# A change to a kernel

A Trainium2 kernel in Tile. Each change is traced through the code before it is run; then its result is given, and at the end why.

## The inputs

From the reference program:

~~~python
D_MODEL = 1024
BATCH = 1
SEQ = 512
DEPTH = 2
HEAD_DIM = 64
HGRN_WIDTH = D_MODEL // 4
HGRN_HEADS = HGRN_WIDTH // HEAD_DIM
HGRN_CHUNK = 64
FOURIER_WIDTH = D_MODEL // 4
FOURIER_GROUPS = FOURIER_WIDTH // HEAD_DIM
ATTN_WIDTH = D_MODEL // 2
ATTN_HEADS = ATTN_WIDTH // HEAD_DIM
MIX_WIDTH = HGRN_WIDTH + FOURIER_WIDTH + ATTN_WIDTH
DILATED_PATTERNS = ((128, 1), (512, 4), (2048, 16))
ROPE_THETA = 10000.0
D_FF = 4 * D_MODEL
RMS_EPS = 1e-6
NEG_BIG = -1e30
IN_SPLITS = (HGRN_WIDTH, HGRN_WIDTH, HGRN_WIDTH, HGRN_WIDTH, HGRN_WIDTH, FOURIER_WIDTH, ATTN_WIDTH, ATTN_WIDTH, ATTN_WIDTH)
IN_WIDTH = sum(IN_SPLITS)
SPLIT_POINTS = [sum(IN_SPLITS[:i + 1]) for i in range(len(IN_SPLITS) - 1)]
kernel_name = "hybrid_hgrn2_fnet_dilated_attn_encoder"
_drawn_inputs = setup_inputs
def setup_inputs(seed: int = 0) -> dict:
    key = jax.random.key(seed)
    ks = jax.random.split(key, 10)
    f32 = jnp.float32
    x = jax.random.normal(ks[0], (BATCH, SEQ, D_MODEL), f32)
    positions = jnp.broadcast_to(jnp.arange(SEQ, dtype=jnp.int32)[None, :], (BATCH, SEQ))
    attn_norm_w = 1.0 + 0.02 * jax.random.normal(ks[1], (DEPTH, D_MODEL), f32)
    w_in = jax.random.normal(ks[2], (DEPTH, D_MODEL, IN_WIDTH), f32) * D_MODEL ** -0.5
    hgrn_lower_bounds = 0.5 * jax.random.normal(ks[3], (DEPTH, 2, HGRN_WIDTH), f32)
    w_out = jax.random.normal(ks[4], (DEPTH, MIX_WIDTH, D_MODEL), f32) * MIX_WIDTH ** -0.5
    mlp_norm_w = 1.0 + 0.02 * jax.random.normal(ks[5], (DEPTH, D_MODEL), f32)
    w_up = jax.random.normal(ks[6], (DEPTH, D_MODEL, D_FF), f32) * D_MODEL ** -0.5
    w_down = jax.random.normal(ks[7], (DEPTH, D_FF, D_MODEL), f32) * D_FF ** -0.5
    final_norm_w = 1.0 + 0.02 * jax.random.normal(ks[8], (D_MODEL,), f32)
    return {"x": x, "positions": positions, "attn_norm_w": attn_norm_w, "w_in": w_in,
            "hgrn_lower_bounds": hgrn_lower_bounds, "w_out": w_out, "mlp_norm_w": mlp_norm_w,
            "w_up": w_up, "w_down": w_down, "final_norm_w": final_norm_w}
def setup_inputs(seed=0):
    import zlib
    import numpy as np
    out = dict(_drawn_inputs(seed))
    spreads = {}
    factors = {'attn_norm_w': 3.82, 'hgrn_lower_bounds': 5.764, 'final_norm_w': 2.994}
    for name, (base, spread) in spreads.items():
        noise = np.random.default_rng([zlib.crc32(name.encode()), seed]).standard_normal(out[name].shape)
        drawn = base * np.exp(spread * noise) if base else spread * noise
        out[name] = __import__('jax').numpy.asarray(drawn.astype(out[name].dtype))
    for name, factor in factors.items():
        out[name] = (out[name] * factor).astype(out[name].dtype)
    return out
~~~

## The kernel

This version passes the check below. Parts that the changes do not touch are left out, as marked.

~~~python
import math
from contextlib import ExitStack
import numpy as np
import concourse.bacc as bacc
import concourse.bass as bass
import concourse.tile as tile
from concourse import mybir
from concourse.bass_utils import run_bass_kernel_spmd
F32 = mybir.dt.float32
FR = mybir.dt.float32r
I32 = mybir.dt.int32
U8 = mybir.dt.uint8
AF = mybir.ActivationFunctionType
OP = mybir.AluOpType
PSUM = bass.MemoryType.PSUM
DRAM = bass.MemoryType.DRAM
D = 1024
S = 512
DEPTH = 2
DFF = 4096
P = 128
KT = D // P
EPS = 1e-6
NEG = -1e30
MAGIC = 12582912.0
NLEV = 5
COLD = 258
LN = (3.0, 3.5, 8.0)
LH = (5.0, 2.5, 2.0, 3.0, 1.0, 2.5)
LA = (5.0, 3.0, 0.8, 1.6)
LM = 2.0
HP = 400
DEEP = 2
START = "dqk{}1"
QUANT = 4
MANUAL = {mybir.EngineType.PE}
BUFS = {"gh": 9, "gm": 8, "ga": 10, "kl": 2, "th": 3, "tq": 3, "ta": 3, "rs": 6, "fss": 4, "ast": 3, "hw": 2,
        "wraw": 3, "wh": 2, "wl": 2, "xh": 1, "xl": 1, "rb": 1, "rr": 1, "pre": 2}
PBUFS = {"mm": 3, "sc": 2, "tr": 2, "pv": 1}
def _split12(a):
    a = np.asarray(a, np.float64)
    m, e = np.frexp(a)
    h = np.ldexp(np.rint(m * 4096.0), e - 12)
    l = (a - h).astype(np.float32).astype(np.float64)
    m, e = np.frexp(l)
    l = np.ldexp(np.rint(m * 4096.0), e - 12)
    return h.astype(np.float32), l.astype(np.float32)
def _constants():
    c = {}
    cf = np.zeros((P, 132), np.float32)
    cf[:, :128] = np.eye(P)
    cf[:, 128] = 1.0 / D
    cf[:64, 129] = 1.0 / 64
    cf[64:, 130] = 1.0 / 64
    inv = (10000.0 ** (-np.arange(0, 64, 2) / 64)).astype(np.float32)
    cf[:, 131] = np.tile(inv, 4)
    c["c_misc"] = cf
    u = np.arange(896)[None, :] - 384
    p = np.arange(P)[:, None]
    d = np.abs(u - p)
    cnt = (d <= 64).astype(int) + ((d % 4 == 0) & (d <= 256)) + (d % 16 == 0)
    lnc = np.full((P, 896), NEG, np.float32)
    lnc[cnt > 0] = np.log(cnt[cnt > 0].astype(np.float64)).astype(np.float32)
    c["c_lnc"] = lnc
    sel = np.zeros((P, 4, P), np.float32)
    for ch in range(4):
        for f in range(32):
            sel[32 * ch + f, ch, f::32] = 1.0
    c["c_sel"] = sel
    m = np.zeros((P, NLEV, 32), np.float32)
    s = (np.arange(P) % 32)[:, None]
    t = np.arange(32)[None, :]
    for lv in range(NLEV):
        b = 1 << lv
        m[:, lv] = (s // (2 * b) == t // (2 * b)) & (s // b != t // b)
    c["c_mask"] = m
    k = np.arange(64)
    ang = 2 * np.pi * (np.outer(k, k) % 64) / 64
    d1 = np.zeros((P, 2, P))
    for g in range(2):
        d1[64 * g:64 * g + 64, 0, 64 * g:64 * g + 64] = np.cos(ang) / 8.0
        d1[64 * g:64 * g + 64, 1, 64 * g:64 * g + 64] = np.sin(ang) / 8.0
    c["c_d1"] = np.stack(_split12(d1))
    tt = np.arange(S)
    sidx = np.arange(COLD)
    ang = 2 * np.pi * (np.outer(tt, sidx) % S) / S
    c2 = np.stack([np.cos(ang), np.sin(ang)]) / math.sqrt(S)
    c2 = c2.reshape(2, 4, P, COLD).transpose(0, 2, 1, 3)
    h, l = _split12(c2)
    c["c_d2"] = np.ascontiguousarray(np.stack([h[0], l[0], h[1], l[1]]).reshape(4, P, 4 * COLD))
    return c
def _inv2pi_parts():
    num = 159154943091895335768883763372514362034459645740456448747667344058896797634226535
    den = 10 ** len(str(num))
    out, tot = [], 0
    for sh in (14, 12, 12, 12, 12):
        num <<= sh
        q = num // den
        num -= q * den
        tot += sh
        out.append(float(q) * 2.0 ** (-tot))
    return out
class Trunk:
    def __init__(self, ctx, tc, t):
        self.tc, self.nc, self.t = tc, tc.nc, t
        pool = lambda name, bufs, **kw: ctx.enter_context(tc.tile_pool(name=name, bufs=bufs, **kw))
        self.cp = pool("cp", 1)
        self.ps = pool("ps", 1, space=PSUM)
        self.dr = pool("dr", 2, space=DRAM)
        self.clk = 0.0
        self.evt = {}
        self.wlist = self.weight_order()
        self.wnext = []
        self.fresh = []
        with tc.manual_schedule(engines=MANUAL):
            self.run()
    def mm(self, out, a, b, **kw):
        n = 1
        for d in out.shape[1:]:
            n *= d
        rate = 2400.0 if b.dtype == FR else 600.0 * 128.0 / max(32, out.shape[0])
        self.clk += max(n / rate, 0.026)
        self.nc.tensor.matmul(out, a, b, **kw)
    def tp(self, out, a, ident):
        self.clk += 0.107
        self.nc.tensor.transpose(out, a, ident)
    def weave(self, streams):
        live = [[g, 0.0] for g in streams]
        while live:
            while self.fresh:
                live.insert(0, [self.fresh.pop(), 0.0])
            times = [self.evt.get(w, 1e9) if isinstance(w, str) else w for _, w in live]
            i = next((i for i, w in enumerate(times) if w <= self.clk), None)
            if i is None:
                i = min(range(len(live)), key=lambda j: times[j])
                assert times[i] < 1e9, [w for _, w in live]
                self.clk = times[i]
            try:
                live[i][1] = next(live[i][0])
            except StopIteration:
                live.pop(i)
    def psum(self, tag, name):
        return self.ps.tile([P, 512], F32, tag=tag, name=name, bufs=PBUFS[tag])
    def buf(self, tag, shape, name, dt=F32):
        return self.cp.tile(shape, dt, tag=tag, name=name, bufs=BUFS[tag])
    def xk(self, k):
        return self.x[k // 2][:, k % 2, :]
    def setup(self):
        nc, cp, t = self.nc, self.cp, self.t
        self.one = cp.tile([P, 1], F32, name="one")
        nc.vector.memset(self.one, 1.0)
        self.preload(AF.Exp, self.one)
        self.nw = cp.tile([P, 2, DEPTH, KT], F32, name="nw")
        nc.sync.dma_start(self.nw, t["nw"])
        lbp = cp.tile([P, DEPTH, 4], F32, name="lbp")
        nc.sync.dma_start(lbp, t["lb"])
        self.lower_bounds(lbp)
        self.new_x("in")
        for k in range(KT):
            nc.sync.dma_start(self.xk(k), t["x"][:, k, :])
            if k == 0:
                self.prefetch()
        self.misc = cp.tile([P, 132], F32, name="misc")
        nc.sync.dma_start(self.misc, t["c_misc"])
        self.ident = self.misc[:, 0:128]
    def preload(self, func, src):
        nc = self.nc
        self.nc.scalar.activation(self.buf("pre", [P, 1], f"pre{len(self.wlist)}_{func.name}"), src, func)
    def setup_mixers(self):
        nc, cp, t = self.nc, self.cp, self.t
        self.lnc = cp.tile([P, 896], F32, name="lnc")
        self.mask = cp.tile([P, NLEV, 32], U8, name="mask")
        pos_i = self.buf("tq", [P, P], "pos_i", I32)
        for c in range(4):
            nc.sync.dma_start(pos_i[32 * c:32 * c + 32], t["pos"][c:c + 1, :].to_broadcast([32, P]))
        mf = self.buf("tq", [P, NLEV, 32], "mask_f")
        nc.sync.dma_start(mf, t["c_mask"])
        sel = self.buf("ga", [P, 4, P], "sel")
        nc.sync.dma_start(sel, t["c_sel"])
        nc.sync.dma_start(self.lnc, t["c_lnc"])
        nc.vector.tensor_copy(self.mask, mf)
        self.rope_args = (pos_i, sel)
    def new_x(self, name):
        self.x = [self.buf("gh", [P, 2, S], f"x_{name}{i}") for i in range(KT // 2)]
    def lower_bounds(self, lbp):
        nc, cp = self.nc, self.cp
        m = cp.tile([P, 4], F32, name="lbm")
        e = cp.tile([P, DEPTH, 4], F32, name="lbe")
        r = cp.tile([P, 4], F32, name="lbr")
        self.lb = cp.tile([P, DEPTH, 4], F32, name="lbv")
        self.oml = cp.tile([P, DEPTH, 4], F32, name="oml")
        nc.vector.tensor_tensor(m, lbp[:, 0], lbp[:, 1], op=OP.max)
        nc.vector.tensor_tensor(e, lbp, m[:, None, :].to_broadcast([P, DEPTH, 4]), op=OP.subtract)
        nc.scalar.activation(e, e, AF.Exp)
        nc.vector.tensor_tensor(r, e[:, 0], e[:, 1], op=OP.add)
        nc.vector.reciprocal(r, r)
        nc.vector.tensor_tensor(e, e, r[:, None, :].to_broadcast([P, DEPTH, 4]), op=OP.mult)
        nc.vector.tensor_tensor(self.lb[:, 0], e[:, 0], e[:, 0], op=OP.subtract)
        nc.vector.tensor_tensor(self.lb[:, 1], e[:, 0], e[:, 1], op=OP.add)
        nc.vector.tensor_tensor(self.lb[:, 1], self.lb[:, 1], e[:, 0], op=OP.subtract)
        nc.vector.tensor_scalar(self.oml, self.lb, -1.0, 1.0, op0=OP.mult, op1=OP.add)
    def rope_tables(self, pos_i, sel):
        nc, cp = self.nc, self.cp
        v = nc.vector
        tl = self.buf("ga", [P, 8, P], "rope_t")
        ang, acc, prod, rnd, a2 = (tl[:, i, :] for i in range(5))
        trig = tl[:, 5:7, :]
        a1 = self.buf("ga", [P, P], "rope_a1", FR)
        v.tensor_copy(ang, pos_i)
        v.tensor_scalar(ang, ang, self.misc[:, 131:132], None, op0=OP.mult)
        v.tensor_copy(a1, ang)
        a1 = a1.bitcast(F32)
        v.tensor_tensor(a2, ang, a1, op=OP.subtract)
        c = _inv2pi_parts()
        v.tensor_scalar(acc, a1, c[4], None, op0=OP.mult)
        for a, k in ((a2, 3), (a1, 3), (a2, 2)):
            v.scalar_tensor_tensor(acc, a, c[k], acc, op0=OP.mult, op1=OP.add)
        for a, k in ((a1, 2), (a2, 1), (a1, 1), (a2, 0), (a1, 0)):
            v.tensor_scalar(prod, a, c[k], None, op0=OP.mult)
            v.tensor_scalar(rnd, prod, MAGIC, MAGIC, op0=OP.add, op1=OP.subtract)
            v.tensor_tensor(prod, prod, rnd, op=OP.subtract)
            v.tensor_tensor(acc, acc, prod, op=OP.add)
        rope = self.buf("ga", [P, 2, S], "rope")
        self.rope = self.dr.tile([P, 2, S], F32, tag="drope", name="drope", bufs=1)
        for i, off in enumerate((0.25, 0.0)):
            if off:
                v.tensor_scalar(prod, acc, off, None, op0=OP.add)
            else:
                v.tensor_copy(prod, acc)
            for _ in range(2):
                v.tensor_scalar(rnd, prod, MAGIC, MAGIC, op0=OP.add, op1=OP.subtract)
                v.tensor_tensor(prod, prod, rnd, op=OP.subtract)
            tr = trig[:, i, :]
            nc.scalar.activation(tr, prod, AF.Sin, scale=2.0 * math.pi)
            ps = self.psum("tr", f"rope_ps{i}")
            for ch in range(4):
                self.mm(ps[:, ch * P:(ch + 1) * P], sel[:, ch, :], tr, start=True, stop=True)
            nc.scalar.activation(rope[:, i, :], ps, AF.Copy)
        nc.scalar.dma_start(self.rope, rope)
    def weight_order(self):
        w, o = self.t, []
        for l in range(DEPTH):
            for i in (4, 0, 1, 5, 2, 3, 6, 7, 8, 9, 10, 11, 12, 13, 18, 19, 14, 15, 16, 17, 20, 21, 22, 23):
                o.append((w["w_in"][l, i], f"in{l}_{i}"))
            for i in range(2):
                o.append((i, f"fc{l}_{i}"))
            for m in range(KT):
                o.append((w["w_out"][l, m], f"wo{l}_{m}"))
            for hf in range(2):
                for f in range(16):
                    o.append((w["w_up"][l, 16 * hf + f], f"up{l}_{16 * hf + f}"))
                if l < DEPTH - 1:
                    for m in range(KT):
                        for c in range(2):
                            o.append((w["w_dn"][hf, m, c], f"dn{l}_{hf}{m}{c}"))
                else:
                    for q in range(4):
                        for c in range(4):
                            o.append((w["w_dt"][hf, q, c], f"dt{l}_{hf}{q}{c}"))
        return o
    def prefetch(self):
        nc = self.nc
        if not self.wlist:
            return
        src, name = self.wlist.pop(0)
        h = self.buf("wh", [P, 1032], f"wh_{name}", FR)
        l = self.buf("wl", [P, 1032], f"wl_{name}", FR)
        if isinstance(src, int):
            nc.gpsimd.dma_start(h, self.t["c_d2"][2 * src])
            nc.gpsimd.dma_start(l, self.t["c_d2"][2 * src + 1])
        else:
            raw = self.buf("wraw", [P, 1024], f"wr_{name}")
            nc.sync.dma_start(raw, src)
            nc.scalar.activation(h[:, :1024], raw, AF.Copy)
            nc.vector.tensor_tensor(l[:, :1024], raw, h[:, :1024].bitcast(F32), op=OP.subtract)
        self.wnext.append((name, h, l))
    def weights(self, name, ahead=True):
        if not self.wnext:
            self.prefetch()
        n, h, l = self.wnext.pop(0)
        assert n == name, (n, name)
        if ahead and not self.wnext:
            self.prefetch()
        return h, l
    def mac3(self, out, triples, start, stop, by_tile=False):
        if by_tile:
            for i, tr in enumerate(triples):
                yield from self.mac3(out, [tr], start and i == 0, stop and i == len(triples) - 1)
                yield 0.0
            return
        seq = [(ah, bh) for ah, al, bh, bl in triples]
        seq += [(ah, bl) for ah, al, bh, bl in triples]
        seq += [(al, bh) for ah, al, bh, bl in triples]
        for i, (a, b) in enumerate(seq):
            self.mm(out, a, b, start=start and i == 0, stop=stop and i == len(seq) - 1, skip_group_check=True)
            if i % QUANT == QUANT - 1:
                yield 0.0
    def rsqrt_small(self, ps, n, name):
        nc = self.nc
        v = nc.vector
        m = self.buf("rs", [P, 8], f"m_{name}")[:, :n]
        s = self.buf("rs", [P, 8], f"s_{name}")[:, :n]
        y = self.buf("rs", [P, 8], f"y_{name}")[:, :n]
        v.tensor_scalar(m, ps, EPS, None, op0=OP.add)
        nc.scalar.activation(s, m, AF.Sqrt)
        v.reciprocal(y, s)
        v.tensor_tensor(s, y, y, op=OP.mult)
        v.tensor_tensor(s, s, m, op=OP.mult)
        v.tensor_scalar(s, s, -0.5, 1.5, op0=OP.mult, op1=OP.add)
        v.tensor_tensor(y, y, s, op=OP.mult)
        return y
    def norm_operands(self, which, layer):
        nc = self.nc
        xh = self.buf("xh", [P, KT, S], f"xh{which}{layer}", FR)
        xl = self.buf("xl", [P, KT, S], f"xl{which}{layer}", FR)
        acc = self.buf("th", [P, S], f"nacc{which}{layer}")
        for k in range(KT):
# ... lines 318 to 336 left out
        ps = self.psum("tr", f"nps{which}{layer}")
# ... lines 338 to 352 left out
    def proj_T(self, name, by_tile=False, tag="mm"):
        h, l = self.weights(name)
        ps = self.psum(tag, f"mm_{name}")
        yield from self.mac3(ps, [(h[:, k * P:(k + 1) * P], l[:, k * P:(k + 1) * P], self.xh[:, k, :], self.xl[:, k, :])
                                  for k in range(KT)], True, True, by_tile)
        return ps
    def proj_tok(self, names, name, xh, xl, evac, tags=("mm", "mm")):
        n = len(tags)
        ps = [self.psum(tag, f"mt_{name}{i}") for i, tag in enumerate(tags)]
# ... lines 362 to 371 left out
    def hgrn_proj(self, layer, p):
        nc = self.nc
        v = nc.vector
        tags = (("mm", "mm", "mm"), ("sc", "sc", "pv"))[p]
        zq = yield from self.proj_T(f"in{layer}_{4 + p}", p == 0, tags[0])
        zz = []
        self.fresh.append(self.hgrn_gates(layer, p, zq, zz))
        for j in range(2):
            zz.append((yield from self.proj_T(f"in{layer}_{2 * p + j}", False, tags[1 + j])))
        self.evt[f"zp{layer}{p}"] = self.clk
# ... lines 382 to 415 left out
    def hgrn_pad(self, lv, k):
        for lo in (0, 64):
            half = lambda z: z[lo:lo + 64].rearrange("p j s -> p (j s)").rearrange("p (n e b) -> p n e b", e=2, b=1 << lv)[:, :, lo // 64, :]
            self.nc.scalar.activation(half(self.kp[lv]), half(k), AF.Copy)
    def hgrn_values(self, layer):
        nc = self.nc
        self.hv = self.buf("gm", [P, 4, 256], f"hv{layer}")
        self.gs = self.buf("gm", [P, 2, S], f"gs{layer}")
        def ev(it, ps):
            nc.scalar.activation(self.hv[:, it, :], ps, AF.Copy, scale=self.rcol[:, it:it + 1])
        yield from self.proj_tok([f"in{layer}_6", f"in{layer}_7"], f"hi{layer}",
                                 lambda k: self.xh[:, k, :], lambda k: self.xl[:, k, :], ev)
        self.evt[f"hv{layer}"] = self.clk + 1.0
    def hgrn_gate(self, layer, p):
        nc = self.nc
        v = nc.vector
        zg = yield from self.proj_T(f"in{layer}_{8 + p}")
        gn = self.buf("th", [P, S], f"hgn{layer}{p}")
        v.tensor_tensor(gn, zg, self.rb, op=OP.mult)
        sg = self.buf("th", [P, S], f"hgs{layer}{p}")
        nc.scalar.activation(sg, gn, AF.Sigmoid)
        v.tensor_tensor(self.gs[:, p, :], gn, sg, op=OP.mult)
        self.evt[f"hg{layer}{p}"] = self.clk + 1.0
    def hgrn_levels(self, layer, p):
# ... lines 440 to 448 left out
        def groups(ps, kk, qq):
            for j in range(2):
                for it in range(4):
                    for g in range(4):
                        c0 = it * P + g * 32
                        cc = j * 128 + it * 32
                        mm(ps[32 * g:32 * g + 32, cc:cc + 32], kk[:, j, c0:c0 + 32], qq[:, j, c0:c0 + 32],
                           start=True, stop=True, skip_group_check=True)
        ps = self.psum(tag, f"hd{layer}{p}")
# ... lines 458 to 460 left out
        at = f.rearrange("p j (a b) -> p j a b", b=P)
# ... lines 462 to 472 left out
                            c0 = it * P + 64 * w
                            cs = slice(c0, c0 + 64)
                            mm(hb[j][64 * w:64 * w + 32, cs], k[0:64, j, c0:c0 + 32], q[0:64, j, cs], start=True, stop=True, skip_group_check=True)
                            mm(hb[j][64 * w + 32:64 * w + 64, cs], k[64:128, j, c0 + 32:c0 + 64], q[64:128, j, cs], start=True, stop=True, skip_group_check=True)
            else:
                for j in range(2):
                    for it in range(4):
                        c0, c1, c2 = it * P, it * P + 64, it * P + 128
                        mm(hb[j][0:64, c1:c2], k[0:64, j, c0:c1], q[0:64, j, c1:c2], start=True, stop=True, skip_group_check=True)
                        mm(hb[j][64:128, c0:c1], k[64:128, j, c1:c2], q[64:128, j, c0:c1], start=True, stop=True, skip_group_check=True)
                for j in range(2):
                    nc.scalar.activation(at[:, j].rearrange("p a b -> p (a b)"), hb[j], AF.Copy)
            nb = S // blk
            te = tot.rearrange("p (n e) -> p n e", e=2)
            if lv > 0:
                new = tots[:, toff:toff + 2 * nb]
                v.tensor_tensor(new, te[:, :, 0], te[:, :, 1], op=OP.mult)
                toff += 2 * nb
                tot = new
                te = tot.rearrange("p (n e) -> p n e", e=2)
            with self.tc.high_priority(offset=HP):
                for z, odd, lo in ((k, 0, 0), (k, 1, 64), (q, 1, 0), (q, 0, 64)):
                    zv = z[lo:lo + 64].rearrange("p j s -> p (j s)").rearrange("p (n e b) -> p n e b", e=2, b=blk)
                    dst = zv[:, :, odd, :]
                    v.tensor_tensor(dst, dst, te[lo:lo + 64, :, 1 - odd, None].to_broadcast([64, nb, blk]), op=OP.mult)
                    if z is k and lo == 64 and lv + 1 < NLEV:
                        self.hgrn_pad(lv + 1, k)
            if lv < NLEV:
                v.copy_predicated(wt.rearrange("p a b c -> p (a b) c"), self.mask[:, lv, None, :].to_broadcast([P, 8, 32]),
                                  ps[:, 0:256].rearrange("p (a c) -> p a c", c=32))
            blk *= 2
            yield self.clk + LH[1]
        af = at.rearrange("p j a b -> p (j a) b")
        for g in range(4):
            gs = slice(32 * g, 32 * g + 32)
            v.tensor_copy(af[gs, :, gs], wt[gs].rearrange("p j a b -> p (j a) b"))
        te = tot.rearrange("p (n e) -> p n e", e=2)
        new = tots[:, toff:toff + 8]
        v.tensor_tensor(new, te[:, :, 0], te[:, :, 1], op=OP.mult)
        new = new.rearrange("p (j a) -> p j a", j=2)
        kt = self.buf("gh", [P, 2, 4, P], f"hkt{layer}{p}")
        st = self.buf("ta", [P, 2, 4, 64], f"hst{layer}{p}")
        nc.gpsimd.memset(st[0:64, :, 0, :], 0.0)
        nc.gpsimd.memset(st[64:128, :, 3, :], 0.0)
        for j in range(2):
            ps = self.psum(tag, f"hk{layer}{p}{j}")
            for a in range(4):
                self.tp(ps[:, a * P:(a + 1) * P], k[:, j, a * P:(a + 1) * P], self.ident)
            nc.scalar.activation(kt[:, j].rearrange("p a b -> p (a b)"), ps, AF.Copy)
        yield self.clk + LH[2]
        yield f"hv{layer}"
        ps = self.psum(("tr", "sc")[p], f"hs{layer}{p}")
        pss = ps.rearrange("p (j a c) -> p j a c", j=2, a=4)
        for j in range(2):
            h = 2 * p + j
            for a in range(3):
                for dr in range(2):
                    lo = 64 * dr
                    mm(pss[lo:lo + 64, j, a + dr, :], kt[:, j, a + dr, lo:lo + 64], self.hv[:, a + dr, 64 * h:64 * h + 64],
                       start=True, stop=True, skip_group_check=True)
        v.tensor_copy(st[0:64, :, 1, :], pss[0:64, :, 0, :])
        v.tensor_copy(st[64:128, :, 2, :], pss[64:128, :, 3, :])
        for j in range(2):
            for a in (1, 2):
                v.scalar_tensor_tensor(st[0:64, j, a + 1, :], st[0:64, j, a, :], new[0:64, j, a:a + 1], pss[0:64, j, a, :],
                                       op0=OP.mult, op1=OP.add)
                b = 3 - a
                v.scalar_tensor_tensor(st[64:128, j, b - 1, :], st[64:128, j, b, :], new[64:128, j, b:b + 1], pss[64:128, j, b, :],
                                       op0=OP.mult, op1=OP.add)
        yield self.clk + LH[3]
        po = self.psum("pv", f"ho{layer}{p}")
        for it in range(4):
            ss = slice(it * P, (it + 1) * P)
            for j in range(2):
                h = 2 * p + j
                mm(po[64 * j:64 * j + 64, ss], self.hv[:, it, 64 * h:64 * h + 64], at[:, j, it, :],
                   start=it == 0, stop=False, skip_group_check=True)
            for j in range(2):
                mm(po[64 * j:64 * j + 64, ss], st[:, j, it, :], q[:, j, ss], start=False, stop=it == 3, skip_group_check=True)
        sq = self.buf("ta", [P, S], f"hsq{layer}{p}")
        nc.scalar.activation(sq, po, AF.Square)
        yield self.clk + LH[4]
        pn = self.psum(("tr", "sc")[p], f"hn{layer}{p}")
        for it in range(4):
            mm(pn[:, 2 * it:2 * it + 2], sq[:, it * P:(it + 1) * P], self.misc[:, 129:131], start=True, stop=True)
        r = self.rsqrt_small(pn[:, 0:8], 8, f"h{layer}{p}")
        yield self.clk + LH[5]
        yield f"hg{layer}{p}"
        pb = self.psum(("tr", "sc")[p], f"hbc{layer}{p}")
        for it in range(4):
            for j in range(2):
                mm(pb[64 * j:64 * j + 64, it * P:(it + 1) * P], r[:, 2 * it + j:2 * it + j + 1].to_broadcast([P, 64]), self.ident,
                   start=True, stop=True, skip_group_check=True)
        rg = self.buf("ta", [P, S], f"hrg{layer}{p}")
        v.tensor_tensor(rg, self.gs[:, p, :], pb, op=OP.mult)
        og = self.buf("ta", [P, S], f"hog{layer}{p}")
        v.tensor_tensor(og, rg, po, op=OP.mult)
        self.mix_in(layer, p, og)
        self.evt[f"ho{layer}{p}"] = self.clk
    def mix_in(self, layer, k, val):
        m = self.buf("gm", [P, 2, S], f"mix{layer}{k}", FR)
        self.nc.scalar.activation(m[:, 0, :], val, AF.Copy)
        self.nc.vector.tensor_tensor(m[:, 1, :], val, m[:, 0, :].bitcast(F32), op=OP.subtract)
        self.mix[k] = m
        self.evt[f"mix{layer}{k}"] = self.clk + LM
    def rope_scale(self, layer):
        nc = self.nc
        self.rr = self.buf("rr", [P, 2, S], f"rr{layer}")
        nc.scalar.dma_start(self.rr, self.rope)
        for i in range(2):
            nc.gpsimd.tensor_tensor(self.rr[:, i, :], self.rr[:, i, :], self.rb, op=OP.mult)
    def attn_qk(self, layer, g, which):
        nc = self.nc
        v = nc.vector
        base = 10 + 4 * g + 2 * which
        p1 = yield from self.proj_T(f"in{layer}_{base}")
        p2 = yield from self.proj_T(f"in{layer}_{base + 1}")
        cos, sin = self.rr[:, 0, :], self.rr[:, 1, :]
        sc = 0.125 if which == 0 else 1.0
        hh = self.buf("ga", [P, 2, S], f"qkh{which}{layer}{g}", FR)
        ll = self.buf("ga", [P, 2, S], f"qkl{which}{layer}{g}", FR)
        dd = self.dr.tile([4, 192, S], F32, tag=f"d{which}", name=f"d{which}{layer}{g}")
        dl = self.dr.tile([4, 64, S], F32, tag="dl", name=f"dl{layer}{g}") if which else None
        for i, (a, b, op) in enumerate(((p1, p2, OP.subtract), (p2, p1, OP.add))):
            ta = self.buf("tq", [P, S], f"ra{which}{layer}{g}{i}")
            tb = self.buf("tq", [P, S], f"rb{which}{layer}{g}{i}")
            v.tensor_tensor(ta, a, cos, op=OP.mult)
            v.tensor_tensor(tb, b, sin, op=OP.mult)
            v.tensor_tensor(ta, ta, tb, op=op)
            nc.scalar.activation(hh[:, i, :], ta, AF.Copy, scale=sc)
            v.scalar_tensor_tensor(ll[:, i, :], ta, sc, hh[:, i, :].bitcast(F32), op0=OP.mult, op1=OP.subtract)
        hs, ls = (b.bitcast(F32).rearrange("p i t -> p (i t)") for b in (hh, ll))
        row = lambda d, a: d[:, a:a + 64, :].rearrange("h (r i) t -> h r (i t)", i=2)
        for a, b in (((64, hs), (128, ls), (0, ls)) if which == 0 else ((0, hs), (64, hs))):
            nc.sync.dma_start(row(dd, a), b)
        if which:
            nc.sync.dma_start(row(dl, 0), ls)
        return dd, dl
    def attn_proj(self, layer, g):
        nc = self.nc
        dq = yield from self.attn_qk(layer, g, 0)
        dk = yield from self.attn_qk(layer, g, 1)
        self.dqk[g] = (dq[0], dk[0], dk[1])
        self.evt[f"dqk{layer}{g}"] = self.clk + 4.0
        va = self.buf("ga", [P, 4, 256], f"va{layer}{g}")
        def ev(it, ps):
            nc.scalar.activation(va[:, it, :], ps, AF.Copy, scale=self.rcol[:, it:it + 1])
        yield from self.proj_tok([f"in{layer}_{18 + 2 * g}", f"in{layer}_{19 + 2 * g}"], f"cv{layer}{g}",
                                 lambda k: self.xh[:, k, :], lambda k: self.xl[:, k, :], ev)
        self.va[g] = va
        self.evt[f"va{layer}{g}"] = self.clk + 1.0
    def attn_load(self, layer, g, pr):
        nc = self.nc
        if pr:
            yield f"qk{layer}{g}0"
        yield f"dqk{layer}{g}"
        hs = slice(2 * pr, 2 * pr + 2)
        qs = self.buf("ga", [P, 2, S], f"qs{layer}{g}{pr}", FR)
        ks = self.buf("ga", [P, 2, S], f"ks{layer}{g}{pr}", FR)
        kl = self.buf("kl", [P, S], f"kl{layer}{g}{pr}", FR)
        dq, dk, dl = self.dqk[g]
        dq2 = dq[hs].rearrange("a r t -> (a r) t")
        nc.gpsimd.dma_start(qs, bass.AP(tensor=dq2.tensor, offset=dq2.offset + 64 * S, ap=[[S, P], [P * S, 2], [1, S]]))
        nc.gpsimd.dma_start(ks, dk[hs, 0:P, :].rearrange("a r t -> r a t"))
        nc.gpsimd.dma_start(kl, dl[hs].rearrange("a r t -> (a r) t"))
        self.qk[g, pr] = (qs, ks, kl)
        self.evt[f"qk{layer}{g}{pr}"] = max(self.clk, self.evt[f"dqk{layer}{g}"]) + LA[0]
    def attn_heads(self, layer):
        nc = self.nc
        v, mm = nc.vector, self.mm
        tiles = [(g, pr, it, j) for g in range(2) for pr in range(2) for it in range(4) for j in range(2)]
        n = len(tiles)
        sc_t, ready, pts, po = {}, {}, {}, {}
        def score(i):
            g, pr, it, j = tiles[i]
            qs, ks, kl = self.qk[g, pr]
            ss = slice(it * P, (it + 1) * P)
            nm = f"{layer}{g}{pr}{j}{it}"
            lo = slice(64 * j, 64 * j + 64)
            sc = self.psum("sc", f"sc{nm}")
            mm(sc, qs[:, j, ss], ks[:, j, :], start=True, stop=False)
            mm(sc, qs[lo, j, ss], kl[lo], start=False, stop=True)
            tt = self.buf("ta", [P, S], f"at{nm}")
            st4 = self.buf("ast", [P, 4], f"ast{nm}")
            v.tensor_tensor_reduce(tt, sc, self.lnc[:, 384 - it * P:384 - it * P + S], 1.0, -3e38, OP.add, OP.max, st4[:, 0:1])
            v.tensor_scalar(st4[:, 1:2], st4[:, 0:1], -1.0, None, op0=OP.mult)
            nc.scalar.activation(tt, tt, AF.Exp, bias=st4[:, 1:2], accum_out=st4[:, 2:3])
            v.reciprocal(st4[:, 3:4], st4[:, 2:3])
            v.tensor_scalar(tt, tt, st4[:, 3:4], None, op0=OP.mult)
            sc_t[i] = tt
            ready[i] = self.clk + LA[1]
        def turn(i):
            g, pr, it, j = tiles[i]
            if j == 0:
                pts[i // 2] = self.buf("ga", [P, 2, 4, P], f"pt{layer}{g}{pr}{it}")
            pt, tt = pts[i // 2], sc_t.pop(i)
            tr = self.psum("tr", f"at_tr{layer}{g}{pr}{j}{it}")
            for jt in range(4):
                self.tp(tr[:, jt * P:(jt + 1) * P], tt[:, jt * P:(jt + 1) * P], self.ident)
            nc.scalar.activation(pt[:, j], tr.rearrange("p (a b) -> p a b", b=P), AF.Copy)
            ready["t", i] = self.clk + LA[2]
        def value(i):
            g, pr, it, _ = tiles[i]
            ss = slice(it * P, (it + 1) * P)
            if it == 0:
                po[g, pr] = self.psum("pv", f"ao{layer}{g}{pr}")
            o, pt, va = po[g, pr], pts.pop(i // 2), self.va[g]
            for jt in range(4):
                for j in range(2):
                    hh = 2 * pr + j
                    mm(o[64 * j:64 * j + 64, ss], va[:, jt, 64 * hh:64 * hh + 64], pt[:, j, jt, :],
                       start=it == 0 and jt == 0, stop=jt == 3, skip_group_check=True)
            if it == 3:
                self.mix_in(layer, 4 + 2 * g + pr, o)
                ready["p"] = self.clk + LA[3]
        never = 1e9
        si = ti = vi = 0
        while vi < n // 2:
# ... lines 691 to 698 left out
            if si < n and si - ti < DEEP and (si // 2 - vi) < 3:
                g, pr, it, j = tiles[si]
                w = 0.0
                if it == 0 and j == 0:
                    w = max(self.evt.get(f"{e}", never) for e in (f"qk{layer}{g}{pr}", f"va{layer}{g}", START.format(layer)))
                if w < never:
                    pick.append((w, 0))
            if not pick:
                yield f"qk{layer}{g}{pr}"
                yield f"va{layer}{g}"
                yield START.format(layer)
                continue
            now = [c for w, c in pick if w <= self.clk]
# ... lines 712 to 723 left out
                score(si)
                si += 1
                if it == 3 and j == 1:
                    self.evt[f"ah{layer}{g}{pr}"] = self.clk
                    if g == 0:
                        self.fresh.append(self.attn_load(layer, 1, pr))
            yield 0.0
    def fourier(self, layer):
        nc, t = self.nc, self.t
        v = nc.vector
        us = []
        d1 = self.buf("tq", [P, 2, 256], f"d1{layer}", FR)
        nc.gpsimd.dma_start(d1, t["c_d1"].rearrange("h p a b -> p h (a b)"))
        for p in range(2):
            pu = yield from self.proj_T(f"in{layer}_{22 + p}")
            u = self.buf("gh", [P, 2, S], f"fu{layer}{p}", FR)
            nc.scalar.activation(u[:, 0, :], pu, AF.Copy)
            v.tensor_tensor(u[:, 1, :], pu, u[:, 0, :].bitcast(F32), op=OP.subtract)
            us.append(u)
        yield self.clk + 1.5
        ab = []
        for it in range(4):
            ps = self.psum("mm", f"f1{layer}{it}")
            ss = slice(it * P, (it + 1) * P)
            for p in range(2):
                yield from self.mac3(ps[:, p * 256:(p + 1) * 256], [(us[p][:, 0, ss], us[p][:, 1, ss], d1[:, 0, :], d1[:, 1, :])], p == 0, True)
            tm = self.buf("th", [P, S], f"ft{layer}{it}")
            nc.scalar.activation(tm, ps, AF.Copy, scale=self.rcol[:, it:it + 1])
            a = self.buf("gh", [P, 2, 2, 256], f"fab{layer}{it}", FR)
            nc.scalar.activation(a[:, 0].rearrange("p a b -> p (a b)"), tm, AF.Copy)
            v.tensor_tensor(a[:, 1].rearrange("p a b -> p (a b)"), tm, a[:, 0].rearrange("p a b -> p (a b)").bitcast(F32), op=OP.subtract)
            ab.append(a)
            yield 0.0
        yield self.clk + 2.5
        pq = [[None, None], [None, None]]
        for i in range(2):
            ch, cl = self.weights(f"fc{layer}_{i}")
            for p in range(2):
                ps = self.psum("mm", f"f2{layer}{p}{i}")
                yield from self.mac3(ps[:, 0:COLD], [(ab[it][:, 0, p, i * P:(i + 1) * P], ab[it][:, 1, p, i * P:(i + 1) * P],
                                                     ch[:, it * COLD:(it + 1) * COLD], cl[:, it * COLD:(it + 1) * COLD]) for it in range(4)], True, True)
                pq[p][i] = ps
                if i == 1:
                    qq = self.buf("th", [P, S], f"fq{layer}{p}")
                    nc.scalar.activation(qq[:, 0:257], pq[p][1][:, 0:257], AF.Copy)
                    yy = self.buf("th", [P, S], f"fy{layer}{p}")
                    v.tensor_tensor(yy[:, 0:257], pq[p][0][:, 0:257], qq[:, 0:257], op=OP.subtract)
                    v.tensor_tensor(yy[:, 511:256:-1], pq[p][0][:, 1:256], qq[:, 1:256], op=OP.add)
                    self.mix_in(layer, 2 + p, yy)
                    yield self.clk + (1.5 if p == 0 else 0.0)
    def side(self, layer):
        yield f"ho{layer}0"
        yield f"ho{layer}1"
        self.fresh.append(self.attn_load(layer, 0, 0))
        self.fresh.append(self.attn_load(layer, 0, 1))
        yield from self.attn_heads(layer)
    def main(self, layer):
        nc = self.nc
        self.mix = [None] * 8
        self.dqk, self.qk, self.va = {}, {}, {}
        self.kp = [self.buf("ga", [P, 2, S], f"kp{layer}{lv}") for lv in range(NLEV)]
        for lv in range(NLEV):
            nc.gpsimd.memset(self.kp[lv], 0.0)
        self.norm_operands(0, layer)
        self.fresh.append(self.norm_stats(0, layer))
        if layer == 0:
            self.setup_mixers()
        yield from self.hgrn_proj(layer, 0)
        yield from self.hgrn_proj(layer, 1)
        yield from self.hgrn_values(layer)
        yield from self.hgrn_gate(layer, 0)
        yield from self.hgrn_gate(layer, 1)
        if layer == 0:
            with self.tc.issue_after(self.late.ins):
                self.rope_tables(*self.rope_args)
        self.rope_scale(layer)
        yield from self.attn_proj(layer, 0)
        yield from self.attn_proj(layer, 1)
        yield from self.fourier(layer)
        yield from self.out_proj(layer)
        yield from self.mlp(layer)
    def out_mac(self, ps, h, l, ks):
        return self.mac3(ps, [(h[:, k * P:(k + 1) * P], l[:, k * P:(k + 1) * P], self.mix[k][:, 0, :], self.mix[k][:, 1, :])
                              for k in ks], 0 in ks, KT - 1 in ks)
    def out_proj(self, layer):
        nc = self.nc
        src = self.t["x"] if layer == 0 else self.spill
        self.new_x(f"a{layer}")
        part = []
        for m in range(KT):
            if m == 0:
                for i in range(2):
                    h, l = self.weights(f"wo{layer}_{i}", i == 0)
                    ps = self.psum("mm", f"mo{layer}{i}")
                    yield from self.out_mac(ps, h, l, (0, 1, 2, 3, 4, 5))
                    part.append((h, l, ps))
                for k in (6, 7):
                    yield f"mix{layer}{k}"
                    yield from self.out_mac(part[0][2], *part[0][:2], (k,))
                self.prefetch()
                ps = part[0][2]
            elif m == 1:
                h, l, ps = part[1]
                yield from self.out_mac(ps, h, l, (6, 7))
            else:
                h, l = self.weights(f"wo{layer}_{m}")
                ps = self.psum("mm", f"mo{layer}{m}")
                yield from self.out_mac(ps, h, l, range(KT))
            xo = self.buf("tq", [P, S], f"xo{layer}{m}")
            nc.sync.dma_start(xo, src[:, m, :])
            nc.vector.tensor_tensor(self.xk(m), xo, ps, op=OP.add)
    def mlp_act(self, layer, f, ps):
        nc = self.nc
        r = self.buf("ta", [P, S], f"mr{layer}{f}")
        nc.vector.scalar_tensor_tensor(r, ps, 0.0, self.rb, op0=OP.max, op1=OP.mult)
        a = self.buf("ga" if f % 16 < 10 else "gm", [P, 2, S], f"ma{layer}{f}", FR)
        nc.scalar.activation(r, r, AF.Square)
        nc.scalar.activation(a[:, 0, :], r, AF.Copy)
        nc.vector.tensor_tensor(a[:, 1, :], r, a[:, 0, :].bitcast(F32), op=OP.subtract)
        return a
    def mlp(self, layer):
        nc = self.nc
        last = layer == DEPTH - 1
        self.norm_operands(1, layer)
        self.fresh.append(self.norm_stats(1, layer))
        if last:
            self.xt = [self.buf("gh", [P, D], f"xtok{it}") for it in range(4)]
            self.fresh.append(self.x_tok())
        for half in range(2):
            a, ps = [], []
            for f in range(16):
                ps.append((yield from self.proj_T(f"up{layer}_{half * 16 + f}", half == 0 and f == 0)))
                if half == 0 and f < 2:
                    continue
                yield f"rb1{layer}"
                while ps:
                    a.append(self.mlp_act(layer, half * 16 + len(a), ps.pop(0)))
            if last:
                if half == 0:
                    yield "xtok"
                if half == 1:
                    fw = self.buf("gm", [P, D], "fw")
                    nc.sync.dma_start(fw, self.t["fw"].to_broadcast([P, D]))
                    xo = [self.buf("gm", [P, D], f"fo{it}") for it in range(4)]
                    ss = [self.buf("fss", [P, 8], f"fss{it}") for it in range(4)]
                for q in range(4):
                    def ev(it, ps, q=q):
                        cs = slice(q * 256, (q + 1) * 256)
                        d = self.xt[it][:, cs]
                        nc.vector.tensor_tensor(d, d, ps, op=OP.add)
                        if half == 1:
                            st = ss[it]
                            o = xo[it][:, cs]
                            nc.scalar.activation(o, d, AF.Square, accum_out=st[:, q:q + 1])
                            if q == 3:
                                r = self.final_scale(it, st)
                            nc.vector.tensor_tensor(o, d, fw[:, cs], op=OP.mult)
                            if 0 < q < 3:
                                nc.vector.tensor_tensor(st[:, q:q + 1], st[:, q:q + 1], st[:, q - 1:q], op=OP.add)
                            if q == 3:
                                nc.scalar.activation(xo[it][:, 0:512], xo[it][:, 0:512], AF.Copy, scale=r)
                                nc.sync.dma_start(self.t["out"][it * P:(it + 1) * P, 0:512], xo[it][:, 0:512])
                                nc.vector.tensor_scalar(xo[it][:, 512:], xo[it][:, 512:], r, None, op0=OP.mult)
                                nc.sync.dma_start(self.t["out"][it * P:(it + 1) * P, 512:], xo[it][:, 512:])
# ... lines 888 to 898 left out
    def x_tok(self):
        nc = self.nc
        yield self.clk + 20.0
        for it in range(4):
            for hf in range(2):
                ps = self.psum("tr", f"xt{it}{hf}")
                for k in range(4):
                    self.tp(ps[:, k * P:(k + 1) * P], self.xk(4 * hf + k)[:, it * P:(it + 1) * P], self.ident)
                nc.vector.tensor_copy(self.xt[it][:, hf * 512:(hf + 1) * 512], ps)
                yield self.clk + 4.0
        self.evt["xtok"] = self.clk
    def final_scale(self, it, st):
        v = self.nc.vector
        m, s, y, e = (st[:, i:i + 1] for i in (4, 5, 6, 7))
        v.tensor_tensor(s, st[:, 2:3], st[:, 3:4], op=OP.add)
        v.tensor_scalar(m, s, 1.0 / D, EPS, op0=OP.mult, op1=OP.add)
        self.nc.scalar.activation(s, m, AF.Sqrt)
        v.reciprocal(y, s)
        v.tensor_tensor(e, y, y, op=OP.mult)
        v.tensor_tensor(e, e, m, op=OP.mult)
        v.tensor_scalar(e, e, -0.5, 1.5, op0=OP.mult, op1=OP.add)
        v.tensor_tensor(y, y, e, op=OP.mult)
        return y
    def run(self):
        self.setup()
        for layer in range(DEPTH):
            self.weave([self.hgrn_levels(layer, 0), self.hgrn_levels(layer, 1), self.side(layer), self.main(layer)])
            if layer + 1 < DEPTH:
                self.spill = self.dr.tile([P, KT, S], F32, tag="spill", name=f"spill{layer}", bufs=1)
                for k in range(KT // 2):
                    self.nc.gpsimd.dma_start(self.spill[:, 2 * k:2 * k + 2, :], self.x[k])
# ... lines 930 to 939 left out
    def chunk_T(w, cols):
        k = w.shape[0] // P
        return w[:, cols].reshape(k, P, len(cols)).transpose(1, 0, 2).reshape(P, -1)
    def chunk_tok(w, cols, k0):
        return chunk_T(w[k0 * P:(k0 + 4) * P], cols)
# ... lines 945 to 981 left out
def build(arrays):
    nc = bacc.Bacc("TRN2", target_bir_lowering=False, num_devices=1)
    t = {}
    for name, a in arrays.items():
        t[name] = nc.dram_tensor(f"in_{name}", a.shape, mybir.dt.from_np(a.dtype), kind="ExternalInput").ap()
    t["out"] = nc.dram_tensor("out_0", (S, D), F32, kind="ExternalOutput").ap()
    with tile.TileContext(nc) as tc:
        with ExitStack() as ctx:
            Trunk(ctx, tc, t)
    return nc
def kernel(**inputs):
    arrays = _layout(**inputs)
    nc = build(arrays)
    r = run_bass_kernel_spmd(nc, [{f"in_{k}": v for k, v in arrays.items()}], core_ids=[0])
    return np.asarray(r.results[0]["out_0"]).reshape(1, S, D)
~~~

## The check

Each version is built for the chip and then run in the instruction-level simulator with its race detector on. The run must end, and the outputs must be finite and agree with the reference within bounds. A version can fail by a data race, a semaphore race, a deadlock, NaN or inf, wrong values, a read of memory that it has not written, or a refusal by the build. The simulator fills memory that was never written with NaN and refuses most reads of bytes that still belong to an earlier tile. Tile gives a tile its slot at its first write; tiles of one tag take their slots in the order in which the code first writes them, while other ready work may be reordered; a deadlock over slots is found when the kernel is built.

## Change 1, to the kernel above

~~~diff
--- before.py
+++ after.py
@@ -31,7 +31,7 @@
 LM = 2.0
 HP = 400
 DEEP = 2
-START = "dqk{}1"
+START = "ho{}1"
 QUANT = 4
 MANUAL = {mybir.EngineType.PE}
 BUFS = {"gh": 9, "gm": 8, "ga": 10, "kl": 2, "th": 3, "tq": 3, "ta": 3, "rs": 6, "fss": 4, "ast": 3, "hw": 2,
@@ -175,7 +175,7 @@
             nc.sync.dma_start(pos_i[32 * c:32 * c + 32], t["pos"][c:c + 1, :].to_broadcast([32, P]))
         mf = self.buf("tq", [P, NLEV, 32], "mask_f")
         nc.sync.dma_start(mf, t["c_mask"])
-        sel = self.buf("ga", [P, 4, P], "sel")
+        sel = self.buf("gm", [P, 4, P], "sel")
         nc.sync.dma_start(sel, t["c_sel"])
         nc.sync.dma_start(self.lnc, t["c_lnc"])
         nc.vector.tensor_copy(self.mask, mf)
@@ -202,10 +202,10 @@
     def rope_tables(self, pos_i, sel):
         nc, cp = self.nc, self.cp
         v = nc.vector
-        tl = self.buf("ga", [P, 8, P], "rope_t")
+        tl = self.buf("gm", [P, 8, P], "rope_t")
         ang, acc, prod, rnd, a2 = (tl[:, i, :] for i in range(5))
         trig = tl[:, 5:7, :]
-        a1 = self.buf("ga", [P, P], "rope_a1", FR)
+        a1 = self.buf("gm", [P, P], "rope_a1", FR)
         v.tensor_copy(ang, pos_i)
         v.tensor_scalar(ang, ang, self.misc[:, 131:132], None, op0=OP.mult)
         v.tensor_copy(a1, ang)
@@ -220,7 +220,7 @@
             v.tensor_scalar(rnd, prod, MAGIC, MAGIC, op0=OP.add, op1=OP.subtract)
             v.tensor_tensor(prod, prod, rnd, op=OP.subtract)
             v.tensor_tensor(acc, acc, prod, op=OP.add)
-        rope = self.buf("ga", [P, 2, S], "rope")
+        rope = self.buf("gm", [P, 2, S], "rope")
         self.rope = self.dr.tile([P, 2, S], F32, tag="drope", name="drope", bufs=1)
         for i, off in enumerate((0.25, 0.0)):
             if off:
@@ -240,7 +240,7 @@
     def weight_order(self):
         w, o = self.t, []
         for l in range(DEPTH):
-            for i in (4, 0, 1, 5, 2, 3, 6, 7, 8, 9, 10, 11, 12, 13, 18, 19, 14, 15, 16, 17, 20, 21, 22, 23):
+            for i in (4, 0, 1, 5, 2, 3, 6, 7, 18, 19, 20, 21, 8, 9, 10, 11, 12, 13, 14, 15, 16, 17, 22, 23):
                 o.append((w["w_in"][l, i], f"in{l}_{i}"))
             for i in range(2):
                 o.append((i, f"fc{l}_{i}"))
@@ -609,11 +609,12 @@
             nc.sync.dma_start(row(dl, 0), ls)
         return dd, dl
     def attn_proj(self, layer, g):
-        nc = self.nc
         dq = yield from self.attn_qk(layer, g, 0)
         dk = yield from self.attn_qk(layer, g, 1)
         self.dqk[g] = (dq[0], dk[0], dk[1])
         self.evt[f"dqk{layer}{g}"] = self.clk + 4.0
+    def attn_values(self, layer, g):
+        nc = self.nc
         va = self.buf("ga", [P, 4, 256], f"va{layer}{g}")
         def ev(it, ps):
             nc.scalar.activation(va[:, it, :], ps, AF.Copy, scale=self.rcol[:, it:it + 1])
@@ -791,6 +792,8 @@
         yield from self.hgrn_proj(layer, 0)
         yield from self.hgrn_proj(layer, 1)
         yield from self.hgrn_values(layer)
+        yield from self.attn_values(layer, 0)
+        yield from self.attn_values(layer, 1)
         yield from self.hgrn_gate(layer, 0)
         yield from self.hgrn_gate(layer, 1)
         if layer == 0:
~~~

### Trace

1. The diff, hunk by hunk.
- `START` becomes `"ho{}1"`: it alters when `attn_heads` may emit its first `score`.
- `sel` moves from tag `ga` (10 slots) to `gm` (8 slots), shape [P,4,P].
- `rope_t` [P,8,P] and `rope_a1` [P,P] move from `ga` to `gm`.
- `rope` [P,2,S] moves from `ga` to `gm`.
- `weight_order`: chunks 18 to 21 move to just after 7 (`wraw`, `wh`, `wl`).
- `attn_proj` is split; `va` (tag `ga`, PSUM `mm`) goes to the new `attn_values`.
- `main` calls `attn_values` for g = 0, 1 after `hgrn_values`.

2. Does the weight order match its use? `main` now consumes 4,0,1, 5,2,3, 6,7, then `18 + 2 * g`, `19 + 2 * g` = 18,19,20,21, then `8 + p` = 8,9, then `base = 10 + 4 * g + 2 * which` = 10 to 17, then 22,23. That equals the new tuple, so `assert n == name` holds.

3. Names in `attn_values`. `self.va` is created at the top of `main`, before the call. `self.rcol` is read at trace time inside `ev`; it is set in left-out lines (`norm_stats`). `hgrn_values` uses the same attribute immediately before in the same generator, so it is already the current layer's value when `attn_values` starts. Each `va[:, it, :]` is written by ScalarE from PSUM before `evt["va.."]` is set, and `attn_heads` demands that event before its first read.

4. Space. `gm` is already sized by `hv` [P,4,256] fp32 = 4096 B. The newcomers are 2048, 4096, 512 and 4096 B, so no slot grows.

5. Can `gm` run out in layer 0? Write order: `sel`, `hv`, `gs`, then `rope_t`, `rope_a1`, `rope`, with `mix0` and `mix1` somewhere among them. That is 8 tiles in 8 slots; the left-out parts of `hgrn_gates` and `hgrn_levels` may add more and are not guessed at. `sel` and `rope_t` free at the rope matmuls, `rope_a1` at the last VectorE product that reads it, `rope` at `nc.scalar.dma_start(self.rope, rope)`, `hv` and `gs` at the end of `hgrn_levels`. All of that is emitted before `mix2` to `mix7`, which then bring the live count to 8. This tag fits.

6. The new `START`. `side` begins with `yield f"ho{layer}0"` and `yield f"ho{layer}1"`, so `"ho{}1"` is already in `evt` when `attn_heads` starts and adds no wait. The first score now needs only `qk{layer}00` and `va{layer}0`. Before, it also needed `dqk{layer}1`, which is set after `attn_qk(layer, 1, 1)` returns. So group 0 scores may now be emitted while `main` is inside `attn_proj(layer, 1)`.

7. Clock estimate. `proj_T` emits 8 × 3 = 24 matmuls at 512/2400 = 0.213, or 5.12 a chunk; a two-chunk `proj_tok` is about 10. Counting only `main`: both `hgrn_proj` end near 31, `hgrn_values` 41, the two `attn_values` 61, the gates 72, `attn_proj(0)` 92, `attn_proj(1)` 113. `hgrn_levels` matmuls (rate 2400 for 32 rows, 1200 for 64) add to these. `ho{layer}p` needs `hg{layer}p`, so it falls after about 72. `hgrn_levels` stands first in `live` and its remaining steps after `hg` hold no yield, so `ho` probably lands inside `attn_proj(0)`. Then `dqk0` = T0 + 4 and `qk00` = T0 + 9, with T0 the end of `attn_proj(0)`.

8. `ga` occupancy, in write order. The five `kp` tiles come first, then `va0`, `va1`: 7 of 10. `kp` are read by level matmuls; those lines are left out, but all of `hgrn_levels` precedes `ho`. `attn_proj(0)` writes `hh`, `ll` twice. The first pair makes 9, the third tile 10, the fourth needs a release. `hh`, `ll` free once their `nc.sync.dma_start` copies finish, which depend only on earlier work. No cycle forms here even with `kp` still live.

9. `ga` during `attn_proj(1)`. With `ho` set, `kp` are free. Live: `va0`, `va1` (2). At T0 + 4 both `attn_load(layer, 0, pr)` streams write `qs`, `ks`: 4 more, making 6. At about T0 + 10 `attn_qk(1, 0)` writes `hh`, `ll`: 8, transient. `pt` tiles: the guard `(si // 2 - vi) < 3` with `DEEP = 2` caps them at 3, and `turn` trails `score`. The peak is 8 + up to 3 = 11 by bare count. Does that close a cycle? `hh`, `ll` need only `p1`, `p2` matmuls emitted before them, then VectorE, ScalarE and DMA. A `pt` written later waits for their release, which needs no later TensorE work. In the other order, `hh`, `ll` arriving after three `pt` would need a `value` matmul emitted afterwards. TensorE reaches it unless a `main` matmul ahead waits for an `mm` slot held by `p1` or `p2`. Those are read by `v.tensor_tensor(ta, a, cos, ...)` and `tb`, through `tq` (3 slots, 4 tiles); the fourth `tq` tile waits for `ta` of i = 0, whose last reader writes `ll`. So a stalled `ll` pins one `mm` bank. A cycle needs 9 long-lived `ga` tiles at that moment: 6 + 3 `pt`.

10. Is 9 reached? At T0 + 10 scoring has just begun, so no `pt` exists. At the second pair (end of `attn_qk(1, 1)`, about T0 + 20 plus interleaved attention time) the tiles take about 3 each: roughly 4 to 6 scores, pair 0 not finished. Three `pt` would need `turn(2*vi+4)`, hence si ≥ 2*vi+5, with two `value` calls overdue; `value` is ready 0.8 after its turn. One or two `pt` is the realistic count: 6 + 2 + 2 = 10 fits. The pick logic is partly left out.

11. `attn_load(layer, 1, pr)` is spawned at the last score of group 0 pair `pr` and does `yield f"dqk{layer}{g}"` before `self.dqk[g]`, so no missing key arises. Its `qs`, `ks` and `kl` (2 slots) replace tiles whose readers, the scores of that pair, are already emitted.

12. Other tags shared through the new overlap. `sc`, `tr`, `pv`, `ta`: HGRN users finish before `ho`, which `side` waits for; layer 0 `rope_ps` (`tr`) is emitted before `attn_proj(0)`. `attn_qk` uses `mm`, `tq`, `ga` and, through `weights`, `wraw`, `wh`, `wl`. `ao` holds the single `pv` slot, and the only `main` use of `pv` printed is in `hgrn_proj`. DRAM tags `d0`, `d1`, `dl` each get one tile per group in each layer.

13. Arithmetic is untouched: same chunks, same `rcol` scale, same `start` flags. `sc` and `o` groups each own their bank tile, so interleaving with `mm` groups clears none of their bits.

14. Weighing. No fault is certain. The possible one is a slot deadlock on `ga` (10 slots), where `va0`, `va1` now live from before the gates and overlap `kp`, then `qs`, `ks`, `pt`, `hh`, `ll`; left-out lines could add tiles. The riskiest new access is the write of `hh`, `ll` in `attn_qk(1, 1)` amid group 0 attention; it is bounded by `si - ti < DEEP and (si // 2 - vi) < 3`. The forecast is a pass, with a build-time deadlock as the runner-up.

Verdict before the run: it passes the check (chance of passing: 62 in 100).

### Result

The version deadlocked.

~~~text
DeadlockException: Deadlock detected!
Tile wh_in0_8_1471 (needed by I-1475, InstActivation from kernel.py::274) is waiting for a slot of tag 'wh' of pool 'cp' (bufs=2); all of that tag's slots are held by wh_in0_20_1270, wh_in0_21_1375.
Tile wr_in0_11_1695 (needed by I-1696, InstDMACopy from kernel.py::273) is waiting for a slot of tag 'wraw' of pool 'cp' (bufs=3); all of that tag's slots are held by wr_in0_10_1582, wr_in0_8_1473, wr_in0_9_1546.
Tile ho01_1444 (needed by I-1445, InstMatmult from kernel.py::123) is waiting for a slot of tag 'pv' of pool 'ps' (bufs=1); all of that tag's slots are held by ho00_1185.
If the tiles on a line above must be live at the same time, raise bufs= for their tag or give some of them another tag.
  line 997, in kernel: nc = build(arrays)
  line 991, in build: with tile.TileContext(nc) as tc:
~~~

## Trying a fix

`ho01` (tag `pv`, one slot) waits for `ho00`; the `wh` line has `wh_in0_8` waiting behind chunks 20 and 21. The last reader of `ho00`, the `og` product in `hgrn_levels(0, 0)`, is traced only after `yield f"hg{layer}{p}"`. That event needs `hgrn_gate(0, 0)`, hence chunk 8. Change 1 put two `attn_values` calls before the gates, so stream 1 emits the `ho01` matmul while stream 0 is still held at `hg00`. TensorE keeps code order (`MANUAL`): the remaining matmuls of chunks 20 and 21, then the gate, stand behind a matmul that needs the gate. `wh_in0_8` and the `wraw` line follow from that. Step 7 put `ho` after the gates but counted no `pv` slot. Both gates must be emitted before the long value projections; a second `pv` slot is no cure for the order. `main` and `weight_order` must move together, for both layers.

~~~diff
--- before.py
+++ after.py
@@ -241,5 +241,5 @@
         w, o = self.t, []
         for l in range(DEPTH):
-            for i in (4, 0, 1, 5, 2, 3, 6, 7, 18, 19, 20, 21, 8, 9, 10, 11, 12, 13, 14, 15, 16, 17, 22, 23):
+            for i in (4, 0, 1, 5, 2, 3, 6, 7, 8, 9, 18, 19, 20, 21, 10, 11, 12, 13, 14, 15, 16, 17, 22, 23):
                 o.append((w["w_in"][l, i], f"in{l}_{i}"))
             for i in range(2):
@@ -793,8 +793,8 @@
         yield from self.hgrn_proj(layer, 1)
         yield from self.hgrn_values(layer)
+        yield from self.hgrn_gate(layer, 0)
+        yield from self.hgrn_gate(layer, 1)
         yield from self.attn_values(layer, 0)
         yield from self.attn_values(layer, 1)
-        yield from self.hgrn_gate(layer, 0)
-        yield from self.hgrn_gate(layer, 1)
         if layer == 0:
             with self.tc.issue_after(self.late.ins):
~~~

Up to the end of the gates, the order in `main` is again that of the passing kernel, so `hg00` should be set before `ho01` is emitted, and `ho00` can be released. The weight order matches its uses: 6, 7, 8, 9, 18 to 21, 10. The values still precede the query and key chunks, and `START` stays. The remaining risk is the overlap of group 0 scores with `attn_proj(1)` on the ten `ga` slots, which the first deadlock hid. Chance of passing: 70 in 100.

The patched version passed the check.

The pass confirms that moving the gates forward ends the deadlock. It cures the fault and gives up having the values ahead of the gates; they still precede the queries and keys. "Both gates must be emitted before" is too strong: the release of `ho00` needs only gate 0, and an event could order the streams instead. A second `pv` slot would break this wait, but `PBUFS` already fills all 8 banks. No printed event yet orders `ho{layer}1` after `ho{layer}0`, at the `po` line, so the patch still rests on the emission order that the clock estimates give.

## Why change 1 failed

The rule comes from the code's `MANUAL = {mybir.EngineType.PE}`: TensorE keeps emission order, so a matmul that waits for a slot must not stand ahead of the TensorE work that frees it. Before the change no printed event ordered the two `po` tiles; likely only the earlier gate let stream 0 pass its last matmuls before stream 1 reached `po`.

On a chip. The build stops while the instructions are being ordered, so no program exists and nothing reaches a chip.

The trace in hindsight. Step 12 missed the fault at "`sc`, `tr`, `pv`, `ta`: HGRN users finish before `ho`, which `side` waits for". That orders HGRN against attention only; the step never asked whether the two `hgrn_levels` streams can collide with each other. Step 14's "No fault is certain" is false, since the build refuses the version. Step 1 listed the last hunk as new calls and missed that it delays `hgrn_gate`. Step 7 had the later gates and the need for `hg{layer}p`, yet did not ask what is held during that wait. The printed code shows it: `po` is written before ``yield f"hg{layer}{p}"`` and read after it.

Step 9's "the fourth `tq` tile waits for `ta` of i = 0" is likely false: `tb` of i = 0 frees sooner, so the inference that a stalled `ll` pins one `mm` bank loses its ground. Step 9 is also wrong that both `attn_load(layer, 0, pr)` streams write at T0 + 4: for `pr` = 1 the code first does ``yield f"qk{layer}{g}0"``, which step 7 puts at T0 + 9. The `ga` deadlock feared in steps 9, 10 and 14 is not in the message, and the patched version, with the same `START` and `gm` moves, builds.

To carry over. When a change delays an event in a kernel whose TensorE order is its emission order, list every tile held across the wait for that event. For each such tag, check whether another stream can emit a matmul into a new tile of the tag while all slots are held and before the matmuls that free one.
